# A change to a kernel

A Trainium2 kernel in Tile. Each change is traced through the code before it is run; then its result is given, and at the end why.

## The inputs

From the reference program:

~~~python
D_MODEL = 1024
BATCH = 1
SEQ = 1024
DEPTH = 1
HEAD_DIM = 64
N_ATTN_HEADS = 8
N_GMLP_GROUPS = 8
D_ATTN = N_ATTN_HEADS * HEAD_DIM
D_GMLP = N_GMLP_GROUPS * HEAD_DIM
D_MIX = D_ATTN + D_GMLP
D_IN = 3 * D_ATTN + 2 * D_GMLP
DILATIONS = ((128, 1), (512, 4), (2048, 16))
ROPE_THETA = 500000.0
ROPE_DIM = HEAD_DIM // 4
CHUNK = 128
D_FF = 2816
CONV_WIDTH = 3
D_PLE = 256
LN_EPS = 1e-5
ALPHA = (2.0 * DEPTH) ** 0.25
BETA = (8.0 * DEPTH) ** -0.25
NEG_INF = -1e30
kernel_name = "hybrid_dilated_attn_gmlp_deepnorm_layer"
_first_inputs = setup_inputs
_narrow_inputs = setup_inputs
~~~

The reference program's inputs, by name, type and shape:

~~~text
x: float32 [1, 1024, 1024]
p: float32 [1, 1, 1024, 256]
positions: int32 [1, 1024]
w_in: float32 [1, 1024, 2560]
ln_z_g: float32 [1, 512]
ln_z_b: float32 [1, 512]
w_s: float32 [1, 8, 128, 128]
b_s: float32 [1, 8, 128]
w_o: float32 [1, 1024, 1024]
ln1_g: float32 [1, 1024]
ln1_b: float32 [1, 1024]
w_ff_a: float32 [1, 1024, 2816]
w_ff_b: float32 [1, 1024, 2816]
conv_w: float32 [1, 3, 2816]
conv_b: float32 [1, 2816]
w_ff_down: float32 [1, 2816, 1024]
ln2_g: float32 [1, 1024]
ln2_b: float32 [1, 1024]
w_ple_gate: float32 [1, 1024, 1024]
b_ple_gate: float32 [1, 1024]
w_ple_in: float32 [1, 256, 1024]
ln3_g: float32 [1, 1024]
ln3_b: float32 [1, 1024]
~~~

## The kernel

This version passes the check below. Parts that the changes do not touch are left out, as marked.

~~~python
import collections
import math
from contextlib import ExitStack
import concourse.bass as bass
import concourse.tile as tile
from concourse import mybir
from concourse._compat import with_exitstack
import concourse._compat as _compat
def _warn_once_fixed(msg, *args, **kwargs):
    kwargs.pop("level", None)
    pass
_compat.warn_once_per_call_stack = _warn_once_fixed
_compat.log.warn_once_per_call_stack = _warn_once_fixed
try:
    import concourse.bass as _b
    _b.log.warn_once_per_call_stack = _warn_once_fixed
except Exception:
    pass
F32 = mybir.dt.float32
F32R = mybir.dt.float32r
I32 = mybir.dt.int32
AF = mybir.ActivationFunctionType
OP = mybir.AluOpType
PSUM = bass.MemoryType.PSUM
DRAM = bass.MemoryType.DRAM
S = 1024
DM = 1024
NT = S // 128
KB = DM // 128
H = 8
DH = 64
DFF = 2816
NF = DFF // 128
NG = NF // 2
DPLE = 256
ALPHA = 2.0 ** 0.25
EPS = 1e-5
NEG = -1e30
INV_FREQ = [1.0, 0.1939227432012558, 0.03760603070259094, 0.007292664609849453,
            0.0014142135623842478, 0.00027424818836152554, 5.3182957344688475e-05,
            1.0313385246263351e-05]
MAGIC = 12582912.0
TWO_PI = (6.28125, 0.0019350051879882812, 3.0199159819567e-07)
PI_CLAMP = 3.1415925
@with_exitstack
def hybrid_layer(ctx, tc, x, xT, pT, pos, w_in, ln_z_g, ln_z_b, w_sT, b_sT, w_o,
# ... lines 47 to 49 left out
    PE, ACT, DVE, POOL, SP = nc.tensor, nc.scalar, nc.vector, nc.gpsimd, nc.sync
    ctx.enter_context(tc.manual_schedule())
    consts = ctx.enter_context(tc.tile_pool(name="consts", bufs=1))
    pool = ctx.enter_context(tc.tile_pool(name="pool", bufs=1))
    small = ctx.enter_context(tc.tile_pool(name="small", bufs=2))
    dram = ctx.enter_context(tc.tile_pool(name="dram", bufs=1, space=DRAM))
    def big(shape, dt, name):
        return pool.tile(shape, dt, name=name, tag="L", bufs=3)
    def page(shape, dt, name):
        return pool.tile(shape, dt, name=name, tag="pg", bufs=24)
    def wpage(shape, dt, name):
        return pool.tile(shape, dt, name=name, tag="w", bufs=12)
    def rawpage(shape):
        return pool.tile(shape, F32, name="raw", tag="raw", bufs=2)
    psR = ctx.enter_context(tc.tile_pool(name="psR", bufs=1, space=PSUM, side="right"))
    psL, n_t, n_d = [], [0], [0]
    def psum_left(name):
        close_psum()
        cm = tc.tile_pool(name=name, bufs=2, space=PSUM)
        psL.extend([cm.__enter__(), cm])
    def close_psum():
        if psL:
            psL[1].__exit__(None, None, None)
            psL.clear()
    def ps1(tag):
        if tag == "T":
            tag = ("D1", "B", "B")[n_t[0] % 3]
            n_t[0] += 1
        if tag == "P":
            return psL[0].tile([128, 512], F32, name=tag, tag=tag, bufs=4)
        if tag in ("S", "O"):
            return psL[0].tile([128, 512], F32, name=tag, tag=tag, bufs=2)
        return psR.tile([128, 512], F32, name=tag, tag=tag, bufs=2 if tag == "B" else 1)
    def psA(name):
        return psL[0].tile([128, 1024], F32, name=name, tag="A", bufs=2)
    def psB(name):
        return ps1("B")
    def psD(name):
        n_d[0] += 1
        return ps1(f"D{(n_d[0] + 1) % 2}")
    def copy(eng, dst, src):
        if eng is ACT:
            ACT.activation(dst, src, AF.Copy)
        else:
            eng.tensor_copy(dst, src)
    def split(hi, lo, src, hi_eng=ACT, lo_eng=DVE):
        copy(hi_eng, hi, src)
        lo_eng.tensor_tensor(lo, src, hi.bitcast(F32), OP.subtract)
    def load_w(src, shape, name, hi_eng=ACT, lo_eng=POOL, parts=1, alloc=wpage):
        raw = rawpage(shape)
        hi = alloc(shape, F32R, name + "h")
        lo = alloc(shape, F32R, name + "l")
        n = shape[1] // parts
        for q in range(parts):
            SP.dma_start(raw[:, q * n:(q + 1) * n], src[:, q * n:(q + 1) * n])
        for q in range(parts):
            sl = slice(q * n, (q + 1) * n)
            split(hi[:, sl], lo[:, sl], raw[:, sl], hi_eng, lo_eng)
        return hi, lo
    def mm3(ps, sh, sl, mh, ml, first, last):
        PE.matmul(ps, sh, mh, start=first, stop=False)
        PE.matmul(ps, sh, ml, start=False, stop=False)
        PE.matmul(ps, sl, mh, start=False, stop=last)
    def bcast(dst, vec, n, eng=SP):
        eng.dma_start(dst, bass.AP(tensor=vec.tensor, offset=vec.offset, ap=[[0, 128], [1, n]]))
        return dst
    ctx.callback(close_psum)
    psum_left("psA1")
    ident = consts.tile([128, 128], F32, name="ident")
    mask = consts.tile([128, S], F32, name="mask")
    posi = consts.tile([128, NT], I32, name="posi")
    inv = consts.tile([128, 8], F32, name="inv")
    bs = consts.tile([128, H], F32, name="bs")
    cw = consts.tile([128, NF, 4], F32, name="cw")
    warm = wpage([128, 512], mybir.dt.bfloat16, "warm")
    DVE.memset(warm, 0.0)
    neghalf = consts.tile([128, 1], F32, name="neghalf")
    POOL.memset(neghalf, -0.5)
    negone = consts.tile([128, 2], F32, name="negone")
    POOL.memset(negone, -1.0)
    cos_t = consts.tile([128, NT, 8], F32, name="cos_t")
    sin_t = consts.tile([128, NT, 8], F32, name="sin_t")
    def ln_stats(src, n, eps=EPS):
        nch = n // 512
        st = small.tile([128, 2, 6], F32, name="st", bufs=2)
        for c in range(nch):
            DVE.bn_stats(st[:, c, :], src[:, c * 512:(c + 1) * 512])
        return ln_rs(st[:, 0:nch, :], eps)
    def ln_rs(st, eps):
        mv = small.tile([128, 2], F32, name="mv", bufs=3)
        DVE.bn_aggr(mv, st)
        rs = small.tile([128, 1], F32, name="rs", bufs=3)
        POOL.tensor_scalar(rs, mv[:, 1:2], eps, None, op0=OP.add)
        POOL.tensor_tensor(rs, rs, neghalf, OP.pow)
        return mv, rs
    def ln_dve(dst, src, mv, rs, g_bc, b_bc):
        DVE.scalar_tensor_tensor(dst, src, mv[:, 0:1], g_bc, op0=OP.subtract, op1=OP.mult)
        DVE.scalar_tensor_tensor(dst, dst, rs[:, 0:1], b_bc, op0=OP.mult, op1=OP.add)
    def ln_act_pool(dst, src, mv, rs, g_bc, b_bc):
        nb = small.tile([128, 1], F32, name="nb", bufs=2)
        DVE.scalar_tensor_tensor(nb, mv[:, 0:1], -1.0, rs, op0=OP.mult, op1=OP.mult)
        ACT.activation(dst, src, AF.Identity, bias=nb[:, 0:1], scale=rs[:, 0:1])
        POOL.tensor_tensor(dst, dst, g_bc, OP.mult)
        POOL.tensor_tensor(dst, dst, b_bc, OP.add)
    x1acc_d = dram.tile([NT, 128, DM], F32, name="x1acc_d")
    x1_d = dram.tile([NT, 128, DM], F32, name="x1_d")
    hid_d = dram.tile([NG, 128, 7, 512], F32, name="hid_d")
    xh = [[None] * 4 for _ in range(2)]
    xl = [[None] * 4 for _ in range(2)]
    def load_x(kh, tp, parts=1):
        raw = page([128, 4, 256], F32, "xraw")
        xh[kh][tp] = page([128, 4, 256], F32R, "xh")
        xl[kh][tp] = page([128, 4, 256], F32R, "xl")
        st = 4 // parts
        for k in range(0, 4, st):
            SP.dma_start(raw[:, k:k + st, :], xT[kh, tp, :, k:k + st, :])
        for k in range(0, 4, st):
            split(xh[kh][tp][:, k:k + st, :], xl[kh][tp][:, k:k + st, :], raw[:, k:k + st, :])
    def xs(a, k, i):
        return a[k // 4][i // 2][:, k % 4, (i % 2) * 128:(i % 2 + 1) * 128]
    class Loader:
        def __init__(self, srcs, shape, name, lo_eng=POOL):
            self.srcs, self.shape, self.name, self.lo_eng = srcs, shape, name, lo_eng
            self.done = []
        def load(self, n=1):
            for _ in range(n):
                self.done.append(load_w(self.srcs[len(self.done)], self.shape, self.name, lo_eng=self.lo_eng))
        def __getitem__(self, k):
            return self.done[k]
    def group(g, lo_eng=DVE):
        return Loader([w_in[g, s] for s in range(4)], [128, 2, 512], "wi", lo_eng)
    W = []
# ... lines 182 to 216 left out
    W = Wu
# ... lines 218 to 220 left out
    def z_norm(i, zz, stats):
        ln_dve(zz, zz, *stats, gbz[:, 0, :], gbz[:, 1, :])
        split(znh[:, i, :], znl[:, i, :], zz)
# ... lines 224 to 236 left out
    def dense_pair(j, W, pa):
        for k in range(KB):
            mh = W[k // 2][0][:, k % 2, :]
            ml = W[k // 2][1][:, k % 2, :]
            for t in range(2):
                i = 2 * j + t
                mm3(pa[:, t * 512:(t + 1) * 512], xs(xh, k, i), xs(xl, k, i), mh, ml, k == 0, k == KB - 1)
            yield
    def run(gen):
        for _ in gen:
            pass
    u = big([128, NT, 512], F32, "u")
    def gmlp(ch):
        for g in range(H):
            ps = (psB if g % 2 else psD)("gps")[:, 0:256]
            psv = ps.rearrange("p (c d) -> p c d", c=4)
            cs, gs = slice(4 * ch, 4 * ch + 4), slice(g * 64, (g + 1) * 64)
            mm3(psv, wsh[:, g, :], wsl[:, g, :], znh[:, cs, gs], znl[:, cs, gs], True, True)
            uv = u[:, cs, gs]
            DVE.scalar_tensor_tensor(uv, psv, bs[:, g:g + 1], uv, op0=OP.add, op1=OP.mult)
            yield
    gms = {}
    def gm_T(i):
        gt = psB("gt")
        for k in range(4):
            PE.transpose(gt[:, k * 128:(k + 1) * 128], u[:, i, k * 128:(k + 1) * 128], ident)
        gm = page([128, 2, 512], F32R, "gm")
        split(gm[:, 0, :], gm[:, 1, :], gt)
        gms[i] = gm
    def wo_mm(ps, a, hf, WO):
        cs = slice(hf * 512, (hf + 1) * 512)
        for k in range(4):
            mm3(ps, a(0, k), a(1, k), WO[k][0][:, cs], WO[k][1][:, cs], k == 0, k == 3)
    WOL = Loader([w_o[4 + k] for k in range(4)], [128, 1024], "wol", DVE)
# ... lines 271 to 303 left out
    def wo_low(i):
        gm = gms.pop(i)
        xr = page([128, DM], F32, "xr")
        ACT.dma_start(xr, x[i * 128:(i + 1) * 128, :])
        for hf in range(2):
            ps = psD("wops")
            wo_mm(ps, lambda hl, k: gm[:, hl, k * 128:(k + 1) * 128], hf, WOL)
            xsl = xr[:, hf * 512:(hf + 1) * 512]
            DVE.scalar_tensor_tensor(xsl, xsl, ALPHA, ps, op0=OP.mult, op1=OP.add)
        if i > 0:
            ACT.dma_start(x1acc_d[i - 1], xrs.pop(i - 1))
        xrs[i] = xr
# ... lines 316 to 330 left out
    for sc in (1024.0, 1.0):
        DVE.tensor_scalar(nn, ang, 1.0 / (2.0 * math.pi * sc), MAGIC, op0=OP.mult, op1=OP.add)
        DVE.tensor_scalar(nn, nn, -MAGIC, None, op0=OP.add)
        for cc in TWO_PI:
            DVE.scalar_tensor_tensor(ang, nn, -cc * sc, ang, op0=OP.mult, op1=OP.add)
    DVE.tensor_scalar(ang, ang, PI_CLAMP, -PI_CLAMP, op0=OP.min, op1=OP.max)
    ACT.activation(sin_t, ang, AF.Sin)
    DVE.tensor_scalar(nn, ang, -1.0, None, op0=OP.mult)
    DVE.tensor_tensor(nn, nn, ang, OP.max)
    DVE.tensor_scalar(nn, nn, -1.0, math.pi / 2, op0=OP.mult, op1=OP.add)
    ACT.activation(cos_t, nn, AF.Sin)
    KE = big([128, 4, S], F32R, "KE")
    KO = big([128, 4, S], F32R, "KO")
    VL = big([128, 4, H, 128], F32R, "VL")
    VP = {}
    def vs(kb):
        if kb < 4:
            return VL[:, kb]
        if kb not in VP:
            VP[kb] = page([128, H, 128], F32R, "VP")
        return VP[kb]
    W = Wv
    Wk = group(1)
    for j in range(4):
# ... lines 355 to 360 left out
        for t in range(2):
            v = vs(2 * j + t)
            split(v[:, :, 0:64], v[:, :, 64:128], pa[:, t * 512:(t + 1) * 512].rearrange("p (h d) -> p h d", h=H))
    def rope(tok, j):
        tv = tok.rearrange("p a (h d) -> p a h d", h=H)
        cb = cos_t[:, 2 * j:2 * j + 2, None, :].to_broadcast([128, 2, H, 8])
        sb = sin_t[:, 2 * j:2 * j + 2, None, :].to_broadcast([128, 2, H, 8])
        r = page([128, 4, 2, H, 8], F32, "rt")
        x1 = tv[:, :, :, 0:8]
        x2 = tv[:, :, :, 8:16]
        POOL.tensor_tensor(r[:, 0], x1, cb, OP.mult)
        POOL.tensor_tensor(r[:, 1], x2, sb, OP.mult)
        POOL.tensor_tensor(r[:, 2], x2, cb, OP.mult)
        POOL.tensor_tensor(r[:, 3], x1, sb, OP.mult)
        POOL.tensor_tensor(x1, r[:, 0], r[:, 1], OP.subtract)
        POOL.tensor_tensor(x2, r[:, 2], r[:, 3], OP.add)
    def tok_T(tok, t, tag="B"):
        kt = ps1(tag)
        for k in range(4):
            PE.transpose(kt[:, k * 128:(k + 1) * 128], tok[:, t, k * 128:(k + 1) * 128], ident)
        return kt.rearrange("p (a b) -> p a b", a=4)
    def k_post(j, tok, t):
        kt = tok_T(tok, t)
        ts = slice((2 * j + t) * 128, (2 * j + t + 1) * 128)
        copy(ACT, KE[0:64, :, ts], kt[0:64])
        copy(ACT, KO[64:128, :, ts], kt[64:128])
        DVE.tensor_tensor(KE[64:128, :, ts], kt[0:64], KE[0:64, :, ts].bitcast(F32), OP.subtract)
        DVE.tensor_tensor(KO[0:64, :, ts], kt[64:128], KO[64:128, :, ts].bitcast(F32), OP.subtract)
    QE, QO, QL = {}, {}, {}
    def q_post(j, t):
# ... lines 391 to 401 left out
        def rest():
            copy(DVE, qe[64:128, :, ts], kt[0:64])
            DVE.tensor_tensor(ql[0:64, :, ts], kt[0:64], qe[0:64, :, ts].bitcast(F32), OP.subtract)
            DVE.tensor_tensor(ql[64:128, :, ts], kt[64:128], qo[64:128, :, ts].bitcast(F32), OP.subtract)
        return rest
    W = Wk
    Wq = group(0)
    post = None
    for j in range(4):
        pa = psA("kps")
        g = dense_pair(j, W, pa)
        if post is not None:
            for t in range(2):
                for _ in range(5 - 3 * t):
# ... lines 416 to 426 left out
    W = Wq
    q_toks = {}
    def q_dense(j):
        tok = page([128, 2, 512], F32, "tok")
        for t in range(2):
            ps = ps1("O") if j == 1 and t == 1 else ps1("D0")
            i = 2 * j + t
            for k in range(KB):
                mm3(ps, xs(xh, k, i), xs(xl, k, i), W[k // 2][0][:, k % 2, :], W[k // 2][1][:, k % 2, :],
                    k == 0, k == KB - 1)
                if k % 2 == 1 and k < KB - 1:
                    yield
            ACT.activation(tok[:, t, :], ps, AF.Copy, scale=0.125)
# ... lines 440 to 453 left out
    WOU = []
    def load_wou():
        for k in range(4):
            raw = rawpage([128, DM])
            hi = wpage([128, DM], F32R, "wouh")
            lo = wpage([128, DM], F32R, "woul")
            WOU.append((hi, lo))
            SP.dma_start(raw, w_o[k])
            if k:
                yield
            for hf in range(2):
                cs = slice(hf * 512, (hf + 1) * 512)
                copy(ACT, hi[:, cs], raw[:, cs])
                yield
                POOL.tensor_tensor(lo[:, cs], raw[:, cs], hi[:, cs].bitcast(F32), OP.subtract)
            if k == 0:
                yield
    unit_state = {}
    mixes = {}
    def unit_PV(I, h, m, pt):
        st = unit_state[I, h]
        if m == 0:
            st["o"] = ps1("O")
        o = st["o"]
        for kb in (2 * m, 2 * m + 1):
            full = kb <= 2 * I
            src = (kb - 2 * m) * 256
            osl = o[:, 0:256] if full else o[:, 128:256]
            wd = 256 if full else 128
            v = vs(kb)[:, h, :]
            for hl in range(2):
                PE.matmul(osl, v, pt[:, hl, src:src + wd], start=kb == 0 and hl == 0,
                          stop=kb == 2 * I + 1 and hl == 1)
    def unit_out(I, h):
        st = unit_state.pop((I, h))
        o = st["o"]
        p, odd = divmod(h, 2)
        if h == 0:
            mixes[I] = wpage([128, 4, 256], F32, "mixf")
        r, r2 = (slice(64, 128), slice(0, 64)) if odd else (slice(0, 64), slice(64, 128))
        ot = small.tile([128, 256], F32, name="ot", bufs=1)
        copy(ACT, ot[r], o[r2, 0:256])
        mix = mixes[I][r, p, :]
        later.append(lambda: DVE.tensor_tensor(mix, o[r, 0:256], ot[r], OP.add))
    x1 = {}
    lnp = []
    def ln1_gen(i, quick):
        xr = x1[i]
        st = small.tile([128, 2, 6], F32, name="st", bufs=2)
        for c in range(2):
            DVE.bn_stats(st[:, c, :], xr[:, c * 512:(c + 1) * 512])
            if not quick:
                yield
        mv = small.tile([128, 2], F32, name="mv", bufs=3)
        DVE.bn_aggr(mv, st)
        rs = small.tile([128, 1], F32, name="rs", bufs=3)
        POOL.tensor_scalar(rs, mv[:, 1:2], EPS, None, op0=OP.add)
        POOL.tensor_tensor(rs, rs, neghalf, OP.pow)
        if quick:
            ln_dve(xr, xr, mv, rs, *lnp)
            SP.dma_start(x1_d[i], xr)
            return
        yield
        nb = small.tile([128, 1], F32, name="nb", bufs=2)
# ... lines 518 to 523 left out
        for par, op in ((lnp[0], OP.mult), (lnp[1], OP.add)):
            for hf in range(2):
# ... lines 526 to 528 left out
                yield
        SP.dma_start(x1_d[i], xr)
    sides = []
    def advance():
        for g in list(sides):
            if next(g, "end") == "end":
                sides.remove(g)
    mix_hl = {}
    def mix_pages():
        return wpage([128, 4, 256], F32R, "mixh"), wpage([128, 4, 256], F32R, "mixl")
    def early_mix(I):
        mh, ml = mix_hl[I] = mix_pages()
        mf = mixes[I]
        copy(ACT, mh[:, 0:3], mf[:, 0:3])
        later.append(lambda: DVE.tensor_tensor(ml[:, 0:3], mf[:, 0:3], mh[:, 0:3].bitcast(F32), OP.subtract))
    def wo_up(I):
        if not lnp:
            lnp.append(bcast(page([128, DM], F32, "g1"), ln1_g, DM))
            lnp.append(bcast(page([128, DM], F32, "b1"), ln1_b, DM))
        mf = mixes.pop(I)
        mh, ml = mix_hl.pop(I, None) or mix_pages()
        for t in range(2):
            xr = x1[2 * I + t] = page([128, DM], F32, "x1")
            SP.dma_start(xr, x1acc_d[2 * I + t])
        for ps in ((slice(3, 4),) if I == 3 else (slice(0, 2), slice(2, 4))):
            copy(ACT, mh[:, ps], mf[:, ps])
            yield "stop"
            DVE.tensor_tensor(ml[:, ps], mf[:, ps], mh[:, ps].bitcast(F32), OP.subtract)
        if I < 3:
            yield "stop"
        for t in range(2):
            xr = x1[2 * I + t]
            ts = slice(t * 128, (t + 1) * 128)
            for hf in range(2):
                cs = slice(hf * 512, (hf + 1) * 512)
                ps = ps1("D1" if I == 3 and hf else "D0")
                for k in range(4):
                    mm3(ps, mh[:, k, ts], ml[:, k, ts], WOU[k][0][:, cs], WOU[k][1][:, cs], k == 0, k == 3)
# ... lines 567 to 571 left out
    def s_chunks(I):
        out = []
        for part in range(2):
            n = (2 * I + part + 1) * 128
            out += [(part, c0, min(512, n - c0), c0 + 512 >= n) for c0 in range(0, n, 512)]
        return out
    def unit_S(I, h, chunk):
        part, c0, w_, last = chunk
        st = unit_state.setdefault((I, h), {})
        n = (2 * I + part + 1) * 128
        p, odd = divmod(h, 2)
        ts = slice(part * 128, (part + 1) * 128)
        q_hi = (QO if odd else QE)[I][:, p, ts]
        K = KO if odd else KE
        r = slice(64, 128) if odd else slice(0, 64)
        q_lo = QL[I][r, p, ts]
        if part == 0 and c0 == 0:
            st["den"] = small.tile([128, 2], F32, name="den", bufs=5)
            st["nmx"] = small.tile([128, 4], F32, name="nmx", bufs=5)
            st["sp"] = page([128, S], F32, "sp")
            st[0] = st["sp"][:, 0:n]
        elif part == 1 and c0 == 0:
            if I < 2:
                st[1] = st["sp"][:, n - 128:2 * n - 128]
            else:
                st["sp2"] = page([128, S], F32, "sp2")
                st[1] = st["sp2"][:, 0:n]
        if I == 0 and part == 1:
            o = st["ps"][:, 128:128 + w_]
        else:
# ... lines 602 to 612 left out
        def ttr():
            DVE.tensor_tensor_reduce(dst, o, mask[:, m0:m0 + w_], op0=OP.add, op1=OP.min,
                                     accum_out=acc, scale=-1.0, scalar=prev)
        return ttr
    def unit_exp(I, h, part):
        st = unit_state[I, h]
        ACT.activation(st[part], st[part], AF.Exp, bias=st["m", part], scale=-1.0,
                       accum_out=st["den"][:, part:part + 1])
    def unit_norm(I, h):
        st = unit_state[I, h]
        rd = small.tile([128, 2], F32, name="rd", bufs=4)
        POOL.tensor_tensor(rd, st["den"], negone, OP.pow)
        for part in range(2):
            POOL.tensor_scalar(st[part], st[part], rd[:, part:part + 1], 1.0, op0=OP.mult, op1=OP.mult)
    def unit_T(I, h, m):
        st = unit_state[I, h]
        pp = ps1("T")
        blocks = [(0, 2 * m), (1, 2 * m)] + ([(0, 2 * m + 1)] if m < I else []) + [(1, 2 * m + 1)]
        for n, (part, kb) in enumerate(blocks):
            PE.transpose(pp[:, n * 128:(n + 1) * 128], st[part][:, kb * 128:(kb + 1) * 128], ident)
        w_ = len(blocks) * 128
        pt = page([128, 2, 512], F32R, "pt")
        copy(ACT, pt[:, 0, 0:w_], pp[:, 0:w_])
        later.append(lambda: DVE.tensor_tensor(pt[:, 1, 0:w_], pp[:, 0:w_], pt[:, 0, 0:w_].bitcast(F32),
                                               OP.subtract))
        return pt
    units = [(I, h) for I in range(4) for h in range(H)]
    pages_of = [1 if I < 2 else 2 for I, h in units]
# ... lines 641 to 643 left out
    def pump(k):
        for _ in range(k):
            while queue:
                r = next(queue[0], "end")
                if r != "end":
                    break
                queue.pop(0)
            if queue and r == "stop":
                return
    def attention(plan):
        slot = 0
# ... lines 655 to 657 left out
        def flush(keep):
            while len(pending) > keep:
                a = pending.pop(0)
                unit_PV(*a)
                if a[2] == a[0]:
                    outs.append(a[:2])
        for n in range(-3, len(units)):
            if n in plan:
                plan[n]()
            news = []
            v = s_ptr
            if v < len(units) and v - n <= 3 and sum(pages_of[max(n, 0):v + 1]) <= 6:
                news = [(v, ch) for ch in s_chunks(units[v][0])]
                s_ptr += 1
            banks = units[n][0] + 1 if n >= 0 else 1
            for m in range(banks):
                take = -(-len(news) // (banks - m))
                ttrs = [unit_S(*units[v], ch) for v, ch in news[:take]]
                for f in ttrs + later:
# ... lines 677 to 681 left out
                for v, ch in news[:take]:
                    if ch[3]:
                        due.append((slot + 1, "e", lambda v=v, p=ch[0]: unit_exp(*units[v], p)))
                        if ch[0] == 1:
                            due.append((slot + 2, "n", lambda v=v: unit_norm(*units[v])))
                news = news[take:]
                if n >= 0:
                    I, h = units[n]
                    pt = unit_T(I, h, m)
                    pending.append((I, h, m, pt))
                    flush(3)
                if posts and slot >= posts[0][0] and posts[0][1] in q_toks:
                    later.append(q_post(*posts.pop(0)[1:]))
                pump(rate[0])
                for o in outs:
# ... lines 697 to 710 left out
    class XOp:
        def __init__(self, alloc):
            self.hl = alloc()
        def dst(self, hl, j):
            cs = slice(j * 128, (j + 1) * 128)
            if len(self.hl) == 1:
                return [(self.hl[0][:, hl, :, cs], slice(0, 4))]
            return [(self.hl[2 * hl + c][:, :, cs], slice(2 * c, 2 * c + 2)) for c in range(2)]
        def mov(self, hl, k):
            if len(self.hl) == 1:
                return self.hl[0][:, hl, k, :]
            return self.hl[2 * hl + k // 2][:, k % 2, :]
    def op_big():
        return [big([128, 2, 4, 512], F32R, "xop")]
    def op_pages(alloc):
        return lambda: [alloc([128, 2, 512], F32R, "xop") for _ in range(4)]
    op_alloc = {"B11": op_big, "B21": op_big, "T2": op_big, "B22": op_pages(wpage),
                "T3": op_pages(page), "T1": op_pages(page), "T4": op_pages(page)}
    xops, tc12, tc34 = {}, {}, {}
    def t_pair(eng, j):
        e, o = x1[2 * j], x1[2 * j + 1]
        t = tc12[j] = page([128, DM], F32, "tc12")
        eng.tensor_tensor(t[:, 0:512], o[:, 0:512], e[:, 0:512], OP.subtract)
        eng.tensor_tensor(t[:, 512:1024], o[:, 512:1024], t[:, 0:512], OP.subtract)
    def t_pair2(eng, j):
        e, o = x1[2 * j], x1[2 * j + 1]
        t = tc34[j] = page([128, DM], F32, "tc34")
        eng.tensor_tensor(t[:, 0:512], o[:, 512:1024], o[:, 0:512], OP.subtract)
        eng.tensor_tensor(t[:, 512:1024], e[:, 512:1024], tc12[j][:, 512:1024], OP.subtract)
    def op_src(op, j):
        if op == "B11":
            return x1[2 * j][:, 0:512]
        if op == "B21":
            return x1[2 * j][:, 512:1024]
        if op == "B22":
            return x1[2 * j + 1][:, 512:1024]
        t = tc12 if op in ("T1", "T2") else tc34
        return t[j][:, 0:512] if op in ("T1", "T3") else t[j][:, 512:1024]
    def op_T(op, j, tag="B", defer=False):
        if op not in xops:
            xops[op] = XOp(op_alloc[op])
        ps = ps1(tag)
        src = op_src(op, j)
        for k in range(4):
            PE.transpose(ps[:, k * 128:(k + 1) * 128], src[:, k * 128:(k + 1) * 128], ident)
        pv = ps.rearrange("p (a b) -> p a b", a=4)
        his, los = xops[op].dst(0, j), xops[op].dst(1, j)
        for hi, sl in his:
            copy(ACT, hi, pv[:, sl])
        def sub():
            for (hi, sl), (lo, _) in zip(his, los):
                DVE.tensor_tensor(lo, pv[:, sl], hi.bitcast(F32), OP.subtract)
        if defer:
            later.append(sub)
        else:
            sub()
    def xt_gen():
        for j in range(2):
            for op in ("B11", "B21"):
                op_T(op, j, tag="S", defer=True)
                yield "stop"
# ... lines 772 to 787 left out
    def at_12():
        pump(20)
        sides.append(wou)
    def at_17():
        while next(wou, "end") != "end":
            pass
        rate[0] = 2
        queue.append(wo_up(0))
    def at_20():
        queue.append(wo_up(1))
    def at_25():
        rate[0] = 1
        queue.append(wo_up(2))
    attention({12: at_12, 17: at_17, 20: at_20, 25: at_25,
               30: lambda: queue.append(xt_gen()), 31: lambda: early_mix(3)})
    pump(100)
    raws = {}
    def load_raw(w, g, e):
        src = w_a if w == 0 else w_b
        r = rawpage([128, DM]) if e == 0 else wpage([128, DM], F32, "wraw")
        SP.dma_start(r, src[2 * g + e])
        raws[w, e] = r
    SEQ = ("A11", "A12", "S2", "S3", "A22", "S1", "S4")
    XOPS = ("B11", "B21", "T2", "T3", "T4", "T1", "B22")
    wops, s24 = {}, {}
    LO, HI = slice(0, 512), slice(512, 1024)
    def prep(q, alloc=None):
        if q >= NG * 14:
            return
        g, r = divmod(q, 14)
        p, w = divmod(r, 2)
        op = SEQ[p]
        alloc = alloc or wpage
        r0, r1 = raws[w, 0], raws.get((w, 1))
        if op == "S2":
            t = s24[w] = page([128, DM], F32, "s24")
            DVE.tensor_tensor(r0[:, LO], r0[:, LO], r1[:, LO], OP.subtract)
            DVE.tensor_tensor(t[:, LO], r1[:, HI], r0[:, LO], OP.subtract)
            DVE.tensor_tensor(t[:, HI], r0[:, HI], t[:, LO], OP.subtract)
            DVE.tensor_tensor(r1[:, LO], r1[:, LO], r1[:, HI], OP.add)
        src = {"A11": (r0, LO), "A12": (r0, HI), "S2": (s24.get(w), LO), "S3": (r0, LO), "A22": (r1, HI),
               "S1": (r1, LO), "S4": (s24.get(w), HI)}[op]
        t = alloc([128, 2, 4, 128], F32R, "wop")
        split(t[:, 0].rearrange("p a b -> p (a b)"), t[:, 1].rearrange("p a b -> p (a b)"), src[0][:, src[1]],
              ACT, POOL)
        wops[q] = t
        if op == "S3" and g + 1 < NG:
            load_raw(w, g + 1, 0)
        if op == "S1" and g + 1 < NG:
            load_raw(w, g + 1, 1)
    banks, ctile, tt = {}, {}, {}
    def eo(t, e):
        return t.rearrange("p (j e c) -> p e j c", e=2, c=128)[:, e]
    def blk(t):
        return t.rearrange("p (j c) -> p j c", c=128)
    def product(q):
        g, r = divmod(q, 14)
        p, w = divmod(r, 2)
        tag = ("P", "P") if p % 2 == 0 else (("D0", "D1") if g == 0 or p == 3 else ("B", "B"))
        bank = banks[p, w] = ps1(tag[w])
        t, x = wops.pop(q), xops[XOPS[p]]
        for k in range(4):
            mm3(bank, t[:, 0, k, :], t[:, 1, k, :], x.mov(0, k), x.mov(1, k), k == 0, k == 3)
    def evac(q):
        g, r = divmod(q, 14)
        p, w = divmod(r, 2)
        if p == 1:
            return
        if p == 0:
            ctile[g, w, 0] = page([128, S], F32, "ct")
        if p == 3:
            ctile[g, w, 1] = page([128, S], F32, "ct")
        c0, c1 = ctile[g, w, 0], ctile.get((g, w, 1))
        bank = blk(banks.pop((p, w)))
        if p == 0:
            copy(ACT, eo(c0, 0), bank)
        if p == 2:
            DVE.tensor_tensor(eo(c0, 1), eo(c0, 0), bank, OP.add)
            DVE.tensor_tensor(eo(c0, 0), eo(c0, 0), blk(banks.pop((1, w))), OP.add)
        if p == 3:
            DVE.tensor_tensor(eo(c1, 1), eo(c0, 1), bank, OP.add)
        if p == 4:
            DVE.tensor_tensor(eo(c1, 0), eo(c1, 1), bank, OP.add)
        if p == 5:
            DVE.tensor_tensor(eo(c1, 1), eo(c1, 1), bank, OP.add)
            DVE.tensor_tensor(eo(c0, 1), eo(c0, 1), bank, OP.add)
        if p == 6:
            DVE.tensor_tensor(eo(c0, 1), eo(c0, 1), bank, OP.add)
    def conv1(g, e):
        f = 2 * g + e
        c = ctile.pop((g, 0, e))
        t = tt[g, e] = page([128, S], F32, "ht")
        ACT.activation(t, c, AF.Identity, bias=cw[:, f, 3:4], scale=cw[:, f, 2:3])
        DVE.scalar_tensor_tensor(t[:, 1:S], c[:, 0:S - 1], cw[:, f, 1:2], t[:, 1:S], op0=OP.mult, op1=OP.add)
        DVE.scalar_tensor_tensor(t[:, 2:S], c[:, 0:S - 2], cw[:, f, 0:1], t[:, 2:S], op0=OP.mult, op1=OP.add)
    def conv2(g, e):
        ACT.activation(tt[g, e], tt[g, e], AF.Gelu)
    def conv3(g, e):
        POOL.tensor_tensor(tt[g, e], tt[g, e], ctile[g, 1, e], OP.mult)
    def hid_out(g):
        t0, t1 = tt.pop((g, 0)), tt.pop((g, 1))
        c0, c1 = ctile.pop((g, 1, 0)), ctile.pop((g, 1, 1))
        DVE.tensor_tensor(blk(c0[:, LO]), eo(t0, 0), eo(t0, 1), OP.subtract)
        DVE.tensor_tensor(blk(c0[:, HI]), eo(t1, 1), blk(c0[:, LO]), OP.subtract)
        DVE.tensor_tensor(blk(c1[:, LO]), eo(t1, 0), blk(c0[:, HI]), OP.subtract)
        DVE.tensor_tensor(blk(c1[:, HI]), eo(t0, 1), eo(t1, 1), OP.add)
        hv = hid_d[g].rearrange("p o (j c) -> p o j c", c=128)
        SP.dma_start(hv[:, 0], eo(t0, 0))
        SP.dma_start(hv[:, 1], eo(t1, 0))
        SP.dma_start(hv[:, 2], eo(t1, 1))
        SP.dma_start(hid_d[g][:, 3:5, :], c0.rearrange("p (a b) -> p a b", a=2))
        SP.dma_start(hid_d[g][:, 5:7, :], c1.rearrange("p (a b) -> p a b", a=2))
    HIDX = {"A11": 0, "A12": 1, "A22": 2, "S3": 3, "S2": 4, "S4": 5, "S1": 6}
    n = 0
    for r in wo_up(3):
        n += 1
        if n == 2:
            for w in range(2):
                load_raw(w, 0, 0)
        if n in (3, 7, 11):
            t_pair(POOL, n // 4)
        if n in (8, 10):
            op_T("B11" if n == 8 else "B21", 2)
        if 12 <= n < 16:
            prep(n - 12, page)
        advance()
    op_T("B11", 3)
    op_T("B21", 3)
    while sides:
        advance()
    psum_left("psP")
    for w in range(2):
        load_raw(w, 0, 1)
    t_pair(DVE, 3)
    first = {3: [("T2", j) for j in range(4)], 4: [("B22", j) for j in range(4)], 5: [("T3", j) for j in range(4)],
             7: [("T4", j) for j in range(4)], 9: [("T1", j) for j in range(4)]}
    todo = collections.defaultdict(list)
    LOOK = 5
    for q in range(NG * 14):
        if q in first:
            for a in first[q]:
                op_T(*a)
            if q == 3:
                for j in range(4):
                    t_pair2(POOL, j)
        product(q)
        if q > 0:
            evac(q - 1)
        for f, *a in todo.pop(q, ()):
            f(*a)
        if q + LOOK >= 4:
            if q == 0:
                prep(4)
            prep(q + LOOK)
        if q % 14 == 0:
            g = q // 14
            for d, f, e in ((12, conv1, 1), (13, conv2, 1), (14, conv3, 1), (14, conv1, 0), (15, conv2, 0),
                            (16, conv3, 0), (18, hid_out, None)):
                todo[q + d].append((f, g) if e is None else (f, g, e))
    evac(NG * 14 - 1)
    for q in sorted(todo):
        for f, *a in todo[q]:
            f(*a)
    DSEQ = ("A11", "A12", "S2", "S4", "S3", "S1", "A22")
    wd0 = []
    for q in range(3):
        wd0.append(big([128, 4, DM], F32, "wd0"))
        n = min(4, NG - 4 * q)
        SP.dma_start(wd0[q][:, 0:n, :], w_down.rearrange("(g e) p n -> e p g n", e=2)[0, :, 4 * q:4 * q + n, :])
    wd1 = []
    for g in range(NG):
        wd1.append(page([128, DM], F32, "wd1"))
        SP.dma_start(wd1[g], w_down[2 * g + 1])
    for i in range(NT):
        x1[i] = page([128, DM], F32, "x1r")
        SP.dma_start(x1[i], x1_d[i])
    aops, bops, araw = {}, {}, {}
    def prep_down(n):
        if n >= 7 * NG:
            return
        p, g = divmod(n, NG)
        if g % 2 == 0:
            m = min(2, NG - g)
            araw[n] = rawpage([128, 2, 512])
            SP.dma_start(araw[n][:, 0:m, :],
                         hid_d[g:g + m].rearrange("g p o n -> p g o n")[:, :, HIDX[DSEQ[p]], :])
            if m == 2:
                araw[n + 1] = araw[n]
        ra = araw.pop(n)[:, g % 2, :]
        A = aops[n] = wpage([128, 2, 512], F32R, "aop")
        split(A[:, 0], A[:, 1], ra, ACT, POOL)
        w0, w1 = wd0[g // 4][:, g % 4, :], wd1[g]
        b11, b12, b21, b22 = w0[:, LO], w0[:, HI], w1[:, LO], w1[:, HI]
        if p == 2:
            DVE.tensor_tensor(b11, b12, b11, OP.subtract)
            src = wpage([128, 512], F32, "t2")
            DVE.tensor_tensor(src, b22, b11, OP.subtract)
            DVE.tensor_tensor(b21, b21, src, OP.subtract)
        elif p == 4:
            DVE.tensor_tensor(b12, b22, b12, OP.subtract)
            src = b12
        else:
            src = (b11, b21, None, b22, None, b11, b21)[p]
        B = bops[n] = wpage([128, 2, 512], F32R, "bop")
        split(B[:, 0], B[:, 1], src)
    DEST = [[(0, 0), (0, 1), (1, 1), (1, 0)], [(0, 0)], [(0, 1), (1, 1), (1, 0)], [(0, 1)], [(1, 1), (1, 0)],
            [(0, 1), (1, 1)], [(1, 0)]]
    touched = set()
    evq = []
    def evac_down(e, hf, j, bank):
        d = x1[2 * j + e][:, HI if hf else LO]
        if (e, hf, j) in touched:
            DVE.tensor_tensor(d, d, bank, OP.add)
        else:
            touched.add((e, hf, j))
            DVE.scalar_tensor_tensor(d, d, ALPHA, bank, op0=OP.mult, op1=OP.add)
    def drain(k):
        for _ in range(min(k, len(evq))):
            evac_down(*evq.pop(0))
    def down_product(p, hook=None):
        tags = ("B", "B", "D0", "D1") if p in (1, 3, 5) else ("P",) * 4
        bank = [ps1(t) for t in tags]
        for g in range(NG):
            n = p * NG + g
            A, B = aops.pop(n), bops.pop(n)
            for j in range(4):
                cs = slice(j * 128, (j + 1) * 128)
                mm3(bank[j], A[:, 0, cs], A[:, 1, cs], B[:, 0], B[:, 1], g == 0, g == NG - 1)
            prep_down(n + 2)
            drain(2)
            if hook:
                hook(g)
        evq.extend((e, hf, j, bank[j]) for e, hf in DEST[p] for j in range(4))
    prep_down(0)
    prep_down(1)
    for p in range(6):
        down_product(p)
    wgh = [big([128, 4, DM], F32R, "wgh0"), big([128, 4, DM], F32R, "wgh1")]
    wgl0 = big([128, 4, DM], F32R, "wgl0")
    wg = []
    def load_gate(k):
        raw = wpage([128, DM], F32, "graw")
        SP.dma_start(raw, w_gate[k])
        hi = wgh[k // 4][:, k % 4, :]
        lo = wgl0[:, k, :] if k < 4 else wpage([128, DM], F32R, "wgl")
        split(hi, lo, raw, ACT, DVE if k % 2 else POOL)
        wg.append((hi, lo))
    plw, plp = [], []
    g2 = bcast(page([128, DM], F32, "g2"), ln2_g, DM, SP)
    b2 = bcast(page([128, DM], F32, "b2"), ln2_b, DM, SP)
    x2T = {}
    def x2_T(i, split_banks=False):
        x2h = page([128, KB, 128], F32R, "x2h")
        x2l = page([128, KB, 128], F32R, "x2l")
        if split_banks:
            pts = [ps1("B"), ps1("B")]
        else:
            pt = psA("x2p")
            pts = [pt[:, 0:512], pt[:, 512:1024]]
        for k in range(KB):
            PE.transpose(pts[k // 4][:, (k % 4) * 128:(k % 4 + 1) * 128], x1[i][:, k * 128:(k + 1) * 128], ident)
        if split_banks:
            for c in range(2):
                split(x2h[:, 4 * c:4 * c + 4, :], x2l[:, 4 * c:4 * c + 4, :],
                      pts[c].rearrange("p (a b) -> p a b", a=4))
        else:
            split(x2h, x2l, pt.rearrange("p (a b) -> p a b", a=KB))
        x2T[i] = (x2h, x2l)
    def gate(i, nxt, mid):
        x2h, x2l = x2T.pop(i)
        ts = slice(i * 128, (i + 1) * 128)
        last = nxt is None
        th = page([128, DM], F32, "th")
        pieces = [slice(0, 512), slice(512, 768), slice(768, 1024)] if last else [slice(0, 512), slice(512, 1024)]
        st = small.tile([128, 3, 6], F32, name="st3", bufs=1)
        for n, cs in enumerate(pieces):
            w_ = cs.stop - cs.start
            pp = psB("pp")[:, 0:w_]
            for k in range(2):
                mm3(pp, plp[k][0][:, ts], plp[k][1][:, ts], plw[k][0][:, cs], plw[k][1][:, cs], k == 0, k == 1)
            ps = psD("gps2")[:, 0:w_]
            for k in range(KB):
                mm3(ps, x2h[:, k, :], x2l[:, k, :], wg[k][0][:, cs], wg[k][1][:, cs], k == 0, k == KB - 1)
            t = th[:, cs]
            DVE.tensor_tensor(t, ps, bg[:, cs], OP.add)
            ACT.activation(t, t, AF.Tanh, scale=0.5)
            DVE.scalar_tensor_tensor(t, t, 1.0, pp, op0=OP.add, op1=OP.mult)
            DVE.scalar_tensor_tensor(t, x1[i][:, cs], 2.0 * ALPHA, t, op0=OP.mult, op1=OP.add)
            if n == 0:
                if not last:
                    x2_T(nxt)
                if mid:
                    mid()
            DVE.bn_stats(st[:, n, :], t)
        mv, rs = ln_rs(st[:, 0:len(pieces), :], 4.0 * EPS)
        if not last:
            ln_act_pool(th, th, mv, rs, g3, b3)
            SP.dma_start(out[i * 128:(i + 1) * 128, :], th)
            return
        a, b, c = pieces
        for cs in (c, a, b):
            DVE.scalar_tensor_tensor(th[:, cs], th[:, cs], mv[:, 0:1], g3[:, cs], op0=OP.subtract, op1=OP.mult)
        POOL.tensor_scalar(th[:, c], th[:, c], rs[:, 0:1], 1.0, op0=OP.mult, op1=OP.mult)
        POOL.tensor_tensor(th[:, c], th[:, c], b3[:, c], OP.add)
        for cs in (a, b):
            DVE.scalar_tensor_tensor(th[:, cs], th[:, cs], rs[:, 0:1], b3[:, cs], op0=OP.mult, op1=OP.add)
            SP.dma_start(out[i * 128:(i + 1) * 128, cs], th[:, cs])
        ACT.dma_start(out[i * 128:(i + 1) * 128, c], th[:, c])
    def ln2(i):
        mv, rs = ln_stats(x1[i], DM)
        return lambda: ln_dve(x1[i], x1[i], mv, rs, g2, b2)
    order = [0, 2, 4, 6, 1, 3, 5, 7]
    rests = []
    def hook(g):
        nonlocal bg, g3, b3
        if 1 <= g < 9:
            load_gate(g - 1)
        if g in (1, 4):
            rests.append(ln2(order[g // 3]))
        if g in (2, 5):
            rests.pop()()
        if g == 6:
            bg = bcast(page([128, DM], F32, "bg"), b_gate, DM)
            plw.append(load_w(w_ple[0], [128, 1024], "wp", alloc=page))
        if g == 7:
            x2_T(0, True)
        if g == 8:
            plw.append(load_w(w_ple[1], [128, 1024], "wp", alloc=page))
        if g == 9:
            for k in range(2):
                plp.append(load_w(pT[k], [128, S], "pt", alloc=page))
    bg = g3 = b3 = None
    down_product(6, hook)
    drain(99)
    psum_left("psA3")
    g3 = bcast(rawpage([128, DM]), ln3_g, DM)
    b3 = bcast(rawpage([128, DM]), ln3_b, DM)
    for n, i in enumerate(order):
        nxt = order[n + 1] if n + 1 < NT else None
        gate(i, nxt, ln2(order[n + 2]) if n + 2 < NT else None)
def kernel(**inputs):
    import numpy as np
    import concourse.bacc as bacc
    from concourse.bass_utils import run_bass_kernel_spmd
    a = {k: np.asarray(v) for k, v in inputs.items()}
    lay = {}
    x = a["x"][0]
    lay["x"] = x
    lay["xT"] = x.T.reshape(2, 4, 128, 4, 256).transpose(0, 3, 2, 1, 4)
    lay["pT"] = a["p"][0, 0].T.reshape(2, 128, S)
    lay["pos"] = a["positions"][0].reshape(NT, 128).T
    lay["w_in"] = a["w_in"][0].reshape(4, 2, 128, 5, 512).transpose(3, 0, 2, 1, 4)
    lay["ln_z_g"] = a["ln_z_g"][0]
    lay["ln_z_b"] = a["ln_z_b"][0]
    lay["w_sT"] = a["w_s"][0].transpose(2, 0, 1)
    lay["b_sT"] = a["b_s"][0].T
    lay["w_o"] = a["w_o"][0].reshape(8, 128, DM)
    lay["ln1_g"] = a["ln1_g"][0]
    lay["ln1_b"] = a["ln1_b"][0]
    lay["w_a"] = a["w_ff_a"][0].reshape(KB, 128, NF, 128).transpose(2, 1, 0, 3)
    lay["w_b"] = a["w_ff_b"][0].reshape(KB, 128, NF, 128).transpose(2, 1, 0, 3)
    cw = np.concatenate([a["conv_w"][0], a["conv_b"]], axis=0)
    lay["conv"] = cw.reshape(4, NF, 128).transpose(2, 1, 0)
    lay["w_down"] = a["w_ff_down"][0].reshape(NF, 128, DM)
    lay["ln2_g"] = a["ln2_g"][0]
    lay["ln2_b"] = a["ln2_b"][0]
    lay["w_gate"] = a["w_ple_gate"][0].reshape(KB, 128, DM)
    lay["b_gate"] = a["b_ple_gate"][0]
    lay["w_ple"] = a["w_ple_in"][0].reshape(2, 128, DM)
    lay["ln3_g"] = a["ln3_g"][0]
    lay["ln3_b"] = a["ln3_b"][0]
    col = np.arange(S)
    delta = (7 - col // 128)[None, :] * 128 + np.arange(128)[:, None] - (col % 128)[None, :]
    cnt = ((delta >= 0) & (delta <= 128)).astype(np.int64)
    cnt = cnt + ((delta >= 0) & (delta <= 512) & (delta % 4 == 0))
    cnt = cnt + ((delta >= 0) & (delta <= 2048) & (delta % 16 == 0))
# ... lines 1164 to 1169 left out
    for name, v in lay.items():
        v = np.ascontiguousarray(v)
        arrays[f"in_{name}_dram"] = v
        args[name] = nc.dram_tensor(f"in_{name}_dram", v.shape, mybir.dt.from_np(v.dtype),
                                    kind="ExternalInput").ap()
    args["out"] = nc.dram_tensor("out_0_dram", (S, DM), F32, kind="ExternalOutput").ap()
# ... lines 1176 to 1180 left out
~~~

## The check

Each version is built for the chip and then run in the instruction-level simulator with its race detector on. The run must end, and the outputs must be finite and agree with the reference within bounds. A version can fail by a data race, a semaphore race, a deadlock, NaN or inf, wrong values, a read of memory that it has not written, or a refusal by the build. The simulator fills memory that was never written with NaN and refuses most reads of bytes that still belong to an earlier tile. Tile gives a tile its slot at its first write; tiles of one tag take their slots in the order in which the code first writes them, while other ready work may be reordered; a deadlock over slots is found when the kernel is built. The race detector takes semaphore waits and drains, with what follows from them, as order. Queue order serves between TensorE's matmuls and transposes, except in the row-tile case below; on another engine it does not order a compute instruction's write after an earlier compute instruction's read, whatever the distance. It also counts as data races, when nothing orders them, two engines on one PSUM bank and 32-partition quadrant, reads included; two matmuls from different row tiles of one tiling mode into one bank and quadrant; and two Pool instructions in which different Q7 cores both read or both write the same 16 partitions, the cores being counted from each operand's start partition. A wait on an engine's compute instruction covers its earlier compute instructions. Most reads of SBUF or PSUM bytes last written under another tensor's name are refused, padding included.

## Change 1, to the kernel above

~~~diff
--- before.py
+++ after.py
@@ -919,6 +919,61 @@
     for w in range(2):
         load_raw(w, 0, 1)
     t_pair(DVE, 3)
+    DSEQ = ("A11", "A12", "S2", "S4", "S3", "S1", "A22")
+    wd0, wd1 = [], []
+    aops, bops, araw = {}, {}, {}
+    def load_wd0(q):
+        wd0.append(big([128, 4, DM], F32, "wd0"))
+        for g in range(4 * q, min(4 * q + 4, NG)):
+            SP.dma_start(wd0[q][:, g % 4, :], w_down[2 * g])
+    def load_wd1(n):
+        for g in range(len(wd1), min(len(wd1) + n, NG)):
+            wd1.append(page([128, DM], F32, "wd1"))
+            SP.dma_start(wd1[g], w_down[2 * g + 1])
+    def load_x1(n):
+        for i in range(len(x1r), min(len(x1r) + n, NT)):
+            x1r.append(i)
+            x1[i] = page([128, DM], F32, "x1r")
+            SP.dma_start(x1[i], x1_d[i])
+    x1r = []
+    starts = [(p, g) for p in range(7) for g in range(0, NG, 2)]
+    def fetch():
+        if not starts:
+            return
+        p, g = starts.pop(0)
+        m = min(2, NG - g)
+        r = rawpage([128, 2, 512])
+        SP.dma_start(r[:, 0:m, :], hid_d[g:g + m].rearrange("g p o n -> p g o n")[:, :, HIDX[DSEQ[p]], :])
+        for c in range(m):
+            araw[p * NG + g + c] = r
+    def prep_down(n):
+        if n >= 7 * NG:
+            return
+        p, g = divmod(n, NG)
+        ra = araw.pop(n)[:, g % 2, :]
+        A = aops[n] = wpage([128, 2, 512], F32R, "aop")
+        split(A[:, 0], A[:, 1], ra, ACT, POOL)
+        if g % 2 or g == NG - 1:
+            fetch()
+        w0 = wd0[g // 4][:, g % 4, :]
+        b11, b12 = w0[:, LO], w0[:, HI]
+        if p:
+            b21, b22 = wd1[g][:, LO], wd1[g][:, HI]
+        if p == 2:
+            DVE.tensor_tensor(b11, b12, b11, OP.subtract)
+            src = wpage([128, 512], F32, "t2")
+            DVE.tensor_tensor(src, b22, b11, OP.subtract)
+            DVE.tensor_tensor(b21, b21, src, OP.subtract)
+        elif p == 4:
+            DVE.tensor_tensor(b12, b22, b12, OP.subtract)
+            src = b12
+        else:
+            src = b11 if p in (0, 5) else b22 if p == 3 else b21
+        B = bops[n] = wpage([128, 2, 512], F32R, "bop")
+        split(B[:, 0], B[:, 1], src)
+    swap = {2: lambda: load_wd0(0), 4: lambda: load_wd0(1), 6: lambda: load_wd0(2), 8: lambda: load_wd1(4),
+            9: fetch, 10: lambda: (load_wd1(4), fetch()), 11: lambda: prep_down(0),
+            12: lambda: load_wd1(3), 13: lambda: prep_down(1)}
     first = {3: [("T2", j) for j in range(4)], 4: [("B22", j) for j in range(4)], 5: [("T3", j) for j in range(4)],
              7: [("T4", j) for j in range(4)], 9: [("T1", j) for j in range(4)]}
     todo = collections.defaultdict(list)
@@ -930,6 +985,8 @@
             if q == 3:
                 for j in range(4):
                     t_pair2(POOL, j)
+        if q >= 14 * (NG - 1) and q % 14 in swap:
+            swap[q % 14]()
         product(q)
         if q > 0:
             evac(q - 1)
@@ -944,52 +1001,6 @@
             for d, f, e in ((12, conv1, 1), (13, conv2, 1), (14, conv3, 1), (14, conv1, 0), (15, conv2, 0),
                             (16, conv3, 0), (18, hid_out, None)):
                 todo[q + d].append((f, g) if e is None else (f, g, e))
-    evac(NG * 14 - 1)
-    for q in sorted(todo):
-        for f, *a in todo[q]:
-            f(*a)
-    DSEQ = ("A11", "A12", "S2", "S4", "S3", "S1", "A22")
-    wd0 = []
-    for q in range(3):
-        wd0.append(big([128, 4, DM], F32, "wd0"))
-        n = min(4, NG - 4 * q)
-        SP.dma_start(wd0[q][:, 0:n, :], w_down.rearrange("(g e) p n -> e p g n", e=2)[0, :, 4 * q:4 * q + n, :])
-    wd1 = []
-    for g in range(NG):
-        wd1.append(page([128, DM], F32, "wd1"))
-        SP.dma_start(wd1[g], w_down[2 * g + 1])
-    for i in range(NT):
-        x1[i] = page([128, DM], F32, "x1r")
-        SP.dma_start(x1[i], x1_d[i])
-    aops, bops, araw = {}, {}, {}
-    def prep_down(n):
-        if n >= 7 * NG:
-            return
-        p, g = divmod(n, NG)
-        if g % 2 == 0:
-            m = min(2, NG - g)
-            araw[n] = rawpage([128, 2, 512])
-            SP.dma_start(araw[n][:, 0:m, :],
-                         hid_d[g:g + m].rearrange("g p o n -> p g o n")[:, :, HIDX[DSEQ[p]], :])
-            if m == 2:
-                araw[n + 1] = araw[n]
-        ra = araw.pop(n)[:, g % 2, :]
-        A = aops[n] = wpage([128, 2, 512], F32R, "aop")
-        split(A[:, 0], A[:, 1], ra, ACT, POOL)
-        w0, w1 = wd0[g // 4][:, g % 4, :], wd1[g]
-        b11, b12, b21, b22 = w0[:, LO], w0[:, HI], w1[:, LO], w1[:, HI]
-        if p == 2:
-            DVE.tensor_tensor(b11, b12, b11, OP.subtract)
-            src = wpage([128, 512], F32, "t2")
-            DVE.tensor_tensor(src, b22, b11, OP.subtract)
-            DVE.tensor_tensor(b21, b21, src, OP.subtract)
-        elif p == 4:
-            DVE.tensor_tensor(b12, b22, b12, OP.subtract)
-            src = b12
-        else:
-            src = (b11, b21, None, b22, None, b11, b21)[p]
-        B = bops[n] = wpage([128, 2, 512], F32R, "bop")
-        split(B[:, 0], B[:, 1], src)
     DEST = [[(0, 0), (0, 1), (1, 1), (1, 0)], [(0, 0)], [(0, 1), (1, 1), (1, 0)], [(0, 1)], [(1, 1), (1, 0)],
             [(0, 1), (1, 1)], [(1, 0)]]
     touched = set()
@@ -1013,13 +1024,17 @@
             for j in range(4):
                 cs = slice(j * 128, (j + 1) * 128)
                 mm3(bank[j], A[:, 0, cs], A[:, 1, cs], B[:, 0], B[:, 1], g == 0, g == NG - 1)
+            if n == 0:
+                evac(14 * NG - 1)
+            for f, *a in todo.pop(14 * NG + n, ()):
+                f(*a)
             prep_down(n + 2)
+            if p == 0 and g > 4:
+                load_x1(2)
             drain(2)
             if hook:
                 hook(g)
         evq.extend((e, hf, j, bank[j]) for e, hf in DEST[p] for j in range(4))
-    prep_down(0)
-    prep_down(1)
     for p in range(6):
         down_product(p)
     wgh = [big([128, 4, DM], F32R, "wgh0"), big([128, 4, DM], F32R, "wgh1")]
~~~

### Trace

1. Hunks in order.
 - Hunk 1: `load_wd0` (tag "L", 3 slots), `load_wd1` and `load_x1` (tag "pg", 24), `fetch` (tag "raw", 2; reads `hid_d`), a new `prep_down` (tag "w", 12), and the `swap` table.
 - Hunk 2: `swap[q % 14]()` runs before `product(q)` for q = 140..153.
 - Hunk 3: the serial tail is removed: the last `evac`, the leftover `todo`, the loads and the old `prep_down`.
 - Hunk 4: `down_product` now runs `evac(153)`, the leftover `todo` and `load_x1(2)`. The two leading `prep_down` calls are gone.

2. Tag "L". Do three `wd0` tiles find slots? The holders are the `op_big` operands B11, B21 and T2. `XOPS` gives B11 to p = 0, B21 to p = 1 and T2 to p = 2. In group 10 their last readers are products 141, 143 and 145. `load_wd0(0)`, `(1)` and `(2)` come before products 142, 144 and 146, so each slot's last reader is already emitted. Both shapes take 16 KiB per partition. `wd0[2]` gets g = 8, 9, 10; its fourth quarter is never written, and g = 10 reads index 2, so it is never read.

3. Tag "raw". The slots hold `raws[0,0]` and `raws[1,0]`. Their last readers are the S3 preps, q = 146 and 147, called in iterations 141 and 142 (`prep(q + LOOK)`). No `load_raw` follows, since `g + 1 < NG` is false. `fetch` at 149 takes (0,0), and at 150 (0,2). `prep_down(0)` at 151 does not fetch. `prep_down(1)` at 153 emits its split, the last reader of the first raw, and only then fetches (0,4). Later fetches follow odd g and g = 10, again after the last reader of a raw. At n = 10 the raw for (0,10) frees and (1,2) is fetched while (1,0) is held: two slots. There are 2 + 6·7 = 44 calls for 42 starts; the surplus returns at `if not starts`.

4. Do fetches read `hid_d` before it is written? `hid_out(9)` is at 126 + 18 = 144. `hid_out(10)` is at 158, that is n = 4. Fetch (0,8) comes from `prep_down(5)` at n = 3 and reads groups 8 and 9. Fetch (0,10) comes from `prep_down(7)` at n = 5, after `hid_out(10)` in the code. Both sides name the `hid_d` DRAM tile, so Tile sees a read after a write and waits for completion. The Trainium skill's DMA page says one queue does not order two DMAs, so that wait is what counts, and Tile emits it from the tracked access. No early read.

5. Tag "w". Before product 151, wops 151 to 153 hold 3 slots and B22 holds 4. The group's `wraw` pair had its last reads in S1 preps 150 and 151 (iterations 145, 146). So 7 are held, and `prep_down(0)` makes 9. Before product 153: one wop, four B22, two for n = 0, two for n = 1, again 9. In the down loop, three steps times two tiles plus `t2` is 7. It fits, and each release is already emitted.

6. Tag "pg" by hand.
 - Before product 148: T4 and T1 hold 8 (T3 ended at 147), one `s24`, three `ct`; 12 in all. Four `wd1` make 16, and `evac(147)` adds the fourth `ct`.
 - Before product 150: T1 4, `ct` 4, `wd1` 8: 16.
 - Before product 152: `ct` 4, `wd1` 11; `conv1` adds an `ht`: 16.
 - n = 5 to 8: `load_x1` adds two pages at a time, 8 in all. With 11 `wd1`, and even with four hidden pages still draining, that is 23.
 - After p = 0: 19, plus `g2` and `b2`, 21. The limit of 24 holds.

7. Is `x1` or `wd1` used before its load? `evq` is extended only at the end of p = 0, so `evac_down` first runs in p = 1, after all eight `x1r` loads at g = 5..8. The last old `x1` readers are `op_T` calls with q ≤ 9. `wd1` is read under `if p:`; the first such call is `prep_down(11)` at n = 9, and all eleven loads are emitted by 152. For p = 0 the conditional picks b11 and never evaluates b21. The source choice for p = 1, 3, 5, 6 is b21, b22, b11, b21, equal to the removed tuple.

8. Leftover work. Keys above 153 belong to g = 10: 154 (`conv3` e = 1, `conv1` e = 0), 155, 156, 158, that is n = 0, 1, 2, 4. All are popped within p = 0. `conv1(10,0)` needs p = 6, w = 0: `evac(152)` runs at q = 153. `conv3(10,0)` at n = 2 needs `evac(153)`, which runs at n = 0 ahead of that `todo`. `conv3(10,1)` needs `evac(151)`, run at 152. Nothing is dropped and the order of updates holds.

9. PSUM tag "P", 4 banks. `down_product(0)` uses `("P",) * 4`, and its four first writes come before `if n == 0: evac(14 * NG - 1)`. Product 153 also holds a P bank (p = 6). Is this a slot deadlock? The bank of 152 was evacuated at q = 153, and those of 148 and 149 earlier, so three are free. `bank[0..2]` take them; `bank[3]` needs the bank of 153, whose reader is a DVE add emitted later. That add needs product 153, already ahead on TensorE, and `ctile[10,1,0]`, complete up to p = 5. The latest DVE work ahead of it in its queue is `evac(150)`, `evac(151)` and `evac(152)`, `conv1(10,1)` and the splits of `prep_down(0)` and `(1)`. Those depend on products up to 152, on ACT, and on DMAs whose slots were settled in steps 2 to 6; none needs `bank[3]`. TensorE waits for DVE, and DVE for nothing later on TensorE.

10. Does the build see the same thing? A tile takes its slot at its first write while other ready work may proceed, so the ready add can release the bank. Whether the manual schedule blocks on emission order across engines is not shown by the printed lines. The dependency graph itself has no cycle. The release also orders the DVE read before TensorE's write of that bank, so there is no bank conflict.

11. Waits across queues. SP meets `wd0`, `wd1`, fetches, `hid_out` stores and `x1r` in code order. Each waits on work emitted earlier, and no awaited product needs a later SP entry: n = 0 and 1 use fetch (0,0), and n = 2 uses (0,2). The gate tiles on "L" still follow the last `wd0` reads, `prep_down(65)` in p = 5. No cycle.

12. Operands. `A` lo on POOL reads SBUF only; the DMAs have SBUF or DRAM ends; `evac` on DVE has one PSUM input. Legal.

13. Weighing: no reader lacks a writer, no sum is lost and no cycle was found. The riskiest access is the fourth P bank at n = 0, closed by `evac(14 * NG - 1)` depending only on earlier work. Forecast: it passes, with a residual risk of a slot deadlock at that place.

Verdict before the run: it passes the check (chance of passing: 81 in 100).

### Result

The version deadlocked.

~~~text
DeadlockException: Deadlock detected!
Tile raw_9297 (needed by I-9300, InstDMACopy from kernel.py::104) is waiting for a slot of tag 'raw' (without tag= or offset=, a tile's tag is its name) of pool 'pool' (bufs=2); all of that tag's slots are held by raw_9204, raw_9260.
If the tiles on a line above must be live at the same time, raise bufs= for their tag or give some of them another tag.
  line 1191, in kernel: with tile.TileContext(nc) as tc:
~~~

## Trying a fix

The message names tag `raw`, 2 slots, and a first write at kernel.py line 104. That line is the `SP.dma_start` in `load_w`, not `fetch`, and `hook` calls it at g = 6 for `w_ple[0]`. In the last pass, `prep_down(71)` fetches (6,8) and `prep_down(73)` fetches (6,10). By that hook only `prep_down(74)` has run, so both raws (raw_9204 and raw_9260) have readers still to come: `prep_down(75)` and `prep_down(76)`. Their ACT and POOL splits stand behind those of `load_w`, which wait for its DMA: a cycle. Formerly (6,10) was loaded only inside `prep_down(76)`. The `fetch()` after odd g set this off. The repair tried here puts the load after `prep_down(75)`; g = 7 does so and keeps the prefetch. The other `load_w` calls, at g = 8 and 9, follow `prep_down(76)`, the last raw reader.

~~~diff
--- before.py
+++ after.py
@@ -1124,6 +1124,6 @@
         if g == 6:
             bg = bcast(page([128, DM], F32, "bg"), b_gate, DM)
+        if g == 7:
             plw.append(load_w(w_ple[0], [128, 1024], "wp", alloc=page))
-        if g == 7:
             x2_T(0, True)
         if g == 8:
~~~

At g = 7 `prep_down(75)` has emitted the last reads of raw (6,8), so `w_ple[0]` takes that slot; at g = 8 `prep_down(76)` has emitted the last read of (6,10) too, and `w_ple[1]` also finds a slot. The loads at g = 9 follow splits already emitted. Tag "pg" has room there, since most `wd1` pages are released, and `plw` keeps its order. Raws of the last pass were placed, so earlier slots evidently resolved. What remains is a race that the deadlock hid, which no printed line suggests. Chance of passing: 88 in 100.

The patched version passed the check.

The run confirms that moving the `w_ple[0]` load to g = 7 cures the slot deadlock for the check, and that no further fault was hidden behind it; the patched version was not run on a chip. The prefetch stays whole. What it gives up is one loop step of lead for that load, at g = 7 instead of g = 6. The remaining raw loads needed no mending.

## Why change 1 failed

The deciding rule is the message's: a tile waits for a slot while all `bufs=2` of its tag are held, and here the release was emitted behind the work that waited. At the g = 6 hook, `prep_down(74)` has read only the first half of (6,8), which frees nothing. Before the change, each pair was fetched in the call that first read it, so one slot was still free at that hook.

On a chip. The build stops while the instructions are being ordered, so no program exists and nothing reaches a chip.

The trace in hindsight. Step 3 went wrong. It closed tag "raw" on "Later fetches follow odd g and g = 10, again after the last reader of a raw", which is true of `fetch` but leaves out another user of the tag. `load_w` begins with `raw = rawpage(shape)`, and the unchanged `hook` calls it at g = 6, 8 and 9. Step 3's own count of two held slots, carried to the hook at g = 6, leaves none for that load.

Step 11's "No cycle" named neither the hook's raw loads nor the ACT and POOL splits behind them. Steps 5 and 6 likewise stopped before the hook's tiles: step 5 leaves out `graw` and `wgl` of `load_gate`, and step 6 the hook's pages. Step 13 named the fourth "P" bank as the likeliest deadlock site. The patched version keeps those lines and passed, so that suspicion is not borne out. The counts of 44 calls and 42 starts recount correctly.

To carry over. When a change takes a tag's slots earlier or holds them longer, as a prefetch does, list every other caller that allocates from that tag, unchanged helpers and hooks included, and count held slots at each such call against the next release in emission order.
